# A change to a kernel

A Trainium2 kernel in raw Bass. Each change is traced through the code before it is run; then its result is given, and at the end why.

## The inputs

From the reference program:

~~~python
D_MODEL = 1024
BATCH = 1
SEQ = 1024
DEPTH = 1
DEC_BATCH = 8
DEC_SEQ = 1
PAST_LEN = 4096
PAGE_SIZE = 128
N_GROUPS = 4
W_GRP = D_MODEL // N_GROUPS
HEAD_DIM = 64
H_A = W_GRP // HEAD_DIM
H_C = W_GRP // HEAD_DIM
H_M = 4
HEAD_DIM_M = W_GRP // H_M
G_B = 4
GB_DIM = W_GRP // G_B
CHUNK = 128
QBLK = 128
C_PAIRS = ((128, 1), (512, 4), (2048, 16))
C_WIN = 2048
N_MEM = 256
N_BUCKETS = 32
MAX_DIST = 2048
CONV_W = 3
D_FF = ((8 * D_MODEL // 3 + 127) // 128) * 128
FORGET_BIAS_MEAN = 2.0
EPS = 1e-6
NEG = -1e30
PROJ_WIDTHS = (W_GRP, W_GRP, W_GRP, H_A, W_GRP, W_GRP, W_GRP, W_GRP, W_GRP, W_GRP)
D_IN = sum(PROJ_WIDTHS)
kernel_name = 'hybrid_fox_sgu_dilated_mem_decoder_step'
_drawn_inputs = setup_inputs
def setup_inputs(seed: int = 0) -> dict:
    key = jax.random.key(seed)
    ks = iter(jax.random.split(key, 40))
    def nrm(shape, scale=1.0):
        return scale * jax.random.normal(next(ks), shape, jnp.float32)
    n_pages = PAST_LEN // PAGE_SIZE
    n_used = DEC_BATCH * n_pages
    n_pool = n_used + (n_used + 3) // 4
    cw = min(C_WIN, PAST_LEN)
    page_table = jax.random.permutation(next(ks), n_pool)[:n_used].reshape(DEC_BATCH, n_pages).astype(jnp.int32)
    return {
        'x_prompt': nrm((BATCH, SEQ, D_MODEL)),
        'x_sample': nrm((DEC_BATCH, DEC_SEQ, D_MODEL)),
        'mem_prompt': nrm((BATCH, N_MEM, D_MODEL)),
        'cache_a_k': nrm((DEPTH, n_pool, PAGE_SIZE, H_A, HEAD_DIM)),
        'cache_a_v': nrm((DEPTH, n_pool, PAGE_SIZE, H_A, HEAD_DIM)),
        'cache_a_logf': jax.nn.log_sigmoid(FORGET_BIAS_MEAN + nrm((DEPTH, n_pool, PAGE_SIZE, H_A))),
        'cache_c_k': nrm((DEPTH, DEC_BATCH, cw, H_C, HEAD_DIM)),
        'cache_c_v': nrm((DEPTH, DEC_BATCH, cw, H_C, HEAD_DIM)),
        'cache_mem_k': nrm((DEPTH, DEC_BATCH, N_MEM, H_M, HEAD_DIM_M)),
        'cache_mem_v': nrm((DEPTH, DEC_BATCH, N_MEM, H_M, HEAD_DIM_M)),
        'state_ffn_conv': nrm((DEPTH, DEC_BATCH, CONV_W - 1, 2 * D_FF)),
        'page_table': page_table,
        'norm_mix': 1.0 + nrm((DEPTH, D_MODEL), 0.02),
        'w_in': nrm((DEPTH, D_MODEL, D_IN), D_MODEL ** -0.5),
        'b_forget': FORGET_BIAS_MEAN + nrm((DEPTH, H_A), 0.5),
        'qk_gain': 1.0 + nrm((DEPTH, 6, HEAD_DIM), 0.02),
        'w_spatial': nrm((DEPTH, G_B, CHUNK, CHUNK), CHUNK ** -0.5),
        'b_spatial': 1.0 + nrm((DEPTH, G_B, CHUNK), 0.1),
        'rel_bias': nrm((N_BUCKETS, H_C), 0.1),
        'norm_mem': 1.0 + nrm((DEPTH, D_MODEL), 0.02),
        'w_mem_kv': nrm((DEPTH, D_MODEL, 2 * W_GRP), D_MODEL ** -0.5),
        'norm_out': 1.0 + nrm((DEPTH, D_MODEL), 0.02),
        'w_out': nrm((DEPTH, D_MODEL, D_MODEL), D_MODEL ** -0.5),
        'norm_ffn': 1.0 + nrm((DEPTH, D_MODEL), 0.02),
        'w_up': nrm((DEPTH, D_MODEL, 2 * D_FF), D_MODEL ** -0.5),
        'conv_w': nrm((DEPTH, CONV_W, 2 * D_FF), CONV_W ** -0.5),
        'conv_b': nrm((DEPTH, 2 * D_FF), 0.02),
        'w_down': nrm((DEPTH, D_FF, D_MODEL), D_FF ** -0.5),
    }
def setup_inputs(seed=0):
    import zlib
    import numpy as np
    out = dict(_drawn_inputs(seed))
    spreads = {}
    factors = {'norm_mix': 2.825,
     'norm_mem': 2.837,
     'norm_out': 3.573,
     'norm_ffn': 2.936,
     'conv_b': 5.106}
    for name, (base, spread) in spreads.items():
        noise = np.random.default_rng([zlib.crc32(name.encode()), seed]).standard_normal(out[name].shape)
        drawn = base * np.exp(spread * noise) if base else spread * noise
        out[name] = jnp.asarray(drawn.astype(out[name].dtype))
    for name, factor in factors.items():
        out[name] = (out[name] * factor).astype(out[name].dtype)
    return out
~~~

## The kernel

This version passes the check below. Parts that the changes do not touch are left out, as marked.

~~~python
import math
import numpy as np
import concourse.bass as bass
from concourse import mybir
from concourse.alu_op_type import AluOpType as ALU
from contextlib import ExitStack
P = 128
DM, SEQ, NSAMP, NMEM = 1024, 1024, 8, 256
COLS = NSAMP + SEQ
KC = DM // P
NT = SEQ // P
WG, HD, NH = 256, 64, 4
# ... lines 13 to 72 left out
def build(nc, t):
# ... lines 74 to 78 left out
    with ctx:
# ... lines 80 to 117 left out
        qhl = at("qhl", [P, 2, SEQ], f32r, row2[2])[0]; khh = at("khh", [P, 2, SEQ], f32r, row2[3])[0]
# ... lines 119 to 193 left out
        def woh(d):
            return wohi0[:, :, :] if d == 0 else wohi[:, d % 2, :, :]
# ... lines 196 to 251 left out
        ps = ctx.enter_context(nc.psum_tensor("ps", [P, 8, 512], f32))
# ... lines 253 to 276 left out
        def S(name):
            if name not in sems:
                sems[name] = ctx.enter_context(nc.semaphore(name))
            return sems[name]
# ... lines 281 to 287 left out
        bank = {k: (6 if k[1] == "S" else (prompt_no[k] + 2 * (k[0] in (2, 3, 4))) % 4) for k in units}
        WID = [w for _, w in BLK] + [512]
# ... lines 290 to 307 left out
        TOK = [(t["mem"][0:P], P, 9), (t["mem"][P:2 * P], P, 10), (t["x_sample"], NSAMP, 0)] + \
# ... lines 309 to 521 left out
        def _(sp):
# ... lines 523 to 531 left out
            def x_load(i):
                c, w, kc, _ = xwhere(i)
# ... lines 534 to 548 left out
            def tok_load(i):
                src, n, _ = TOK[i]
# ... lines 551 to 728 left out
            sp.wait_ge(S("wo_split"), 1)
            sp.dma_start(wost(2)[:, :, :], t["w_outL"][DORD[2]]).then_inc(S("wgt_ld0"), 16)
            sp.wait_ge(S("wo_split"), 2)
# ... lines 732 to 766 left out
            for d in range(KC):
# ... lines 768 to 772 left out
                if 4 <= d + 3 < KC:
                    sp.wait_ge(S("wo_split"), d + 2)
# ... lines 775 to 929 left out
        def _(pe):
# ... lines 931 to 993 left out
            def qk(g):
# ... lines 995 to 1020 left out
                if two(H):
                    q0 = qtile(g) * P
                    for c in range(0, W, 512):
                        w = min(512, W - c)
                        out = ps[:, bank_ + c // 512, 0:w]
                        pe.matmul(out, qhl[:, p, q0:q0 + P], khh[:, p, c:c + w], start=True, stop=False)
                        i = pe.matmul(out, q1c[0:HD + 2, p, q0:q0 + P], klc[:, p, c:c + w], start=False, stop=True)
                else:
                    q_ = qhl if s < 4 else q1c
                    for a in range(2):
                        q0, c = a * 512 + (s % 4) * P, a * NMEM
                        out = ps[:, bank_, c:c + NMEM]
                        pe.matmul(out, q_[:, p, q0:q0 + P], khh[:, p, c:c + NMEM], start=True, stop=False)
# ... lines 1034 to 1098 left out
                    pe.sem_inc(S("z_done"), 1)
                if k == (0, 2):
                    gains()
                    page_transposes()
                if k == (0, 6):
                    page_sums()
                if k == (2, 1):
                    pe.wait_ge(S("forget"), 3)
                    pe.wait_ge(S("lft_cp"), 4)
                    pe.matmul(ps[:, 7, 0:32], ustr, lf[:, 0:32], start=True, stop=False)
                    pe.matmul(ps[:, 7, 0:32], ones, npre[:, :], start=False, stop=True).then_inc(S("csum_pe"), 1)
                if k == (2, 3):
                    pe.wait_ge(S("forget"), 4)
                    pe.transpose(ps[0:32, 7, 64:64 + P], fb[:, 0:32], ident).then_inc(S("csum_pe"), 1)
                if b == 2 and tt not in ("S", 0, 1):
                    sgu(tt - 2)
                if k == (3, "S"):
                    sgu(6)
                if k == (3, 0):
                    sgu(7)
            def tp(g):
                nb = nblk(g)
                T_.wait("s_exp", g + 1)
                T_.wait("s_eva", g)
                for j in range(min(nb, 4)):
                    i = pe.transpose(ps[:, 4, j * P:(j + 1) * P], lg[:, g % 2, j * P:(j + 1) * P], ident)
                i.then_inc(S("s_tpa"), 1)
                if nb > 4:
                    T_.wait("s_evb", big_to[g])
                    T_.wait("tail_cp", 2)
                    for j in range(4, nb):
                        i = pe.transpose(ps[:, 5, (j - 4) * P:(j - 3) * P], lg[:, g % 2, j * P:(j + 1) * P], ident)
                    i.then_inc(S("s_tpb"), 1)
            def pv_(g):
                H, s = divmod(g, NT)
                hp, nb = PAIR[H], nblk(g)
                T_.wait(f"v_ld{hp % 2}", 16 * (hp // 2 + 1))
                T_.wait("dve_set", 7)
                T_.wait("s_eva", g + 1)
                T_.wait("s_evb", big_to[g + 1])
                T_.wait("s_o", g)
                for j in range(nb):
                    if two(H):
                        i = pe.matmul(ps[:, 6, 0:HD + 1], pts[:, g % 2, j, :], vst[:, hp % 2, j, VCOL[H % 2]],
                                      start=(j == 0), stop=(j == nb - 1))
                    else:
                        a, m = divmod(j, 2)
                        i = pe.matmul(ps[:, 6, a * (HD + 1):(a + 1) * (HD + 1)], pts[:, g % 2, j, :], vst[:, hp % 2, m, VCOL[a]],
                                      start=(m == 0), stop=(m == 1))
                i.then_inc(S("s_pv"), 1)
            def v_sum(k):
                n, first, final = vset(k)
                T_.wait("dve_set", 7)
                T_.wait(f"vr_ld{k % 4}", v_total(k))
                T_.wait("e_act", 1 if k < 32 else 2 if k < NVA else 3 if n < 10 else 4)
                if first:
                    T_.wait("acc_cp", n)
                for q in range(4):
                    if k < NVA:
                        e_, v = sA[:, k // 8, 4 * (k % 8) + q, :], vring[:, k % 4, q, :]
                    else:
                        grp, c, b0 = cm[k - NVA]
                        nk = CROWS[c] if grp == DIL else P
                        e_, v = (sC if grp == DIL else sM)[0:nk, c, b0 + q, :], vring[0:nk, k % 4, q, :]
                    m = pe.matmul(ps[32 * q:32 * q + NH, 7, 0:WG], e_, v, start=first, stop=final)
                m.then_inc(S("v_used"), 1)
            def turn(x):
                tt = XT[x]
                T_.wait("o_scaled", x + 1)
                if x < 2:
                    T_.wait("s_nm", STEPS - 1 + x)
                if x == 2:
                    T_.wait("den_cp", 1)
                    T_.wait("s_o", STEPS)
                if x == 4:
                    T_.wait("s_eva", STEPS)
                if x > 2:
                    T_.wait("o_lo", (1, 2, 3, 5, 6, 8)[x - 3])
                r = NSAMP if tt == "S" else P
                for j in range(KC):
# ... lines 1179 to 1191 stand in the diff
                    prep(1, piece)
                mine = V_AT.get(g, ())
                late = [k for k in mine if any(vset(n)[1] for n in mine if n <= k)]
                for k in mine:
                    if k not in late:
                        v_sum(k)
                if g == STEPS - 6:
                    T_.wait("acc_cp", NSET)
                    T_.wait("esum", 3)
                    for x in range(3):
                        for h in range(NH):
# ... lines 1203 to 1208 stand in the diff
                    v_sum(k)
                if g in TURN_MAX:
                    i = TURN_MAX[g]
                    grp, a, b, bank_, c0 = GMAX[i]
                    T_.wait("pm", i + 1)
                    T_.wait("s_nm", g)
                    pe.transpose(ps[0:b - a, bank_, c0:c0 + P], small[:, grp, a:b], ident).then_inc(S("mx_pe"), 1)
                if g in SEND_MAX:
                    i = SEND_MAX[g]
                    grp, a, b, bank_, c0 = GMAX[i]
                    T_.wait("mx", i + 1)
                    T_.wait("s_nm", g)
                    pe.matmul(ps[:, bank_, c0 + P:c0 + P + b - a], mxb[0:b - a, :], ident[0:b - a, 0:b - a], start=True, stop=True)\
                        .then_inc(S("mx_pe"), 1)
                if STEPS - 1 <= g < STEPS + 1:
                    turn(g - STEPS + 1)
            def product(par, lhs_hi, lhs_lo, rhs_hi, rhs_lo, nk, before=None):
                for n in range(nk):
                    kc = n
                    if before:
                        before(n)
                        kc = DORD[n]
                    for ch in range(3):
                        out = ps[:, 3 * par + ch, 0:CH]
                        cs = slice(ch * CH, (ch + 1) * CH)
                        pe.matmul(out, lhs_hi(kc), rhs_hi(kc)[:, cs], start=(n == 0), stop=False)
                        pe.matmul(out, lhs_hi(kc), rhs_lo(kc)[:, cs], start=False, stop=False)
                        i = pe.matmul(out, lhs_lo(kc), rhs_hi(kc)[:, cs], start=False, stop=(n == nk - 1))
                return i
            def out_part(d, ch, turns={}):
                cs = OPART[ch]
                out = ps[:, 3 * d + ch, 0:cs.stop - cs.start]
                for kc in range(KC):
                    pe.matmul(out, woh(d)[:, kc, :], hhi[:, kc, cs], start=(kc == 0), stop=False)
                    pe.matmul(out, woh(d)[:, kc, :], hlo[:, kc, cs], start=False, stop=False)
                    m = pe.matmul(out, wolo[:, d, kc, :], hhi[:, kc, cs], start=False, stop=(kc == KC - 1))
# ... lines 1245 to 1252 stand in the diff
            out_part(1, 2, {3: 4})
            turn(5)
            pe.wait_ge(S("o_lo"), 5)
            out_part(0, 1, {1: 6, 5: 7})
            pe.wait_ge(S("o_lo"), 7)
            out_part(1, 1, {7: 8})
            pe.wait_ge(S("o_lo"), 9)
            out_part(0, 0).then_inc(S("out_pe"), 1)
            out_part(1, 0).then_inc(S("out_pe"), 1)
            for d in range(2, KC - 1):
                pe.wait_ge(S("wo_split"), d + 1)
                pe.wait_ge(S("x2_add"), d - 1)
                product(d % 2, lambda kc: woh(d)[:, kc, :], lambda kc: wolo[:, d % 2, kc, :],
                        lambda kc: hhi[:, kc, :], lambda kc: hlo[:, kc, :], KC).then_inc(S("out_pe"), 1)
            pe.wait_ge(S("wo_split"), KC)
            pe.wait_ge(S("x2_add"), KC - 2)
            for kc in range(KC):
                for ch in range(3):
                    out = ps[:, 5 + ch, 0:CH]
                    cs = slice(ch * CH, (ch + 1) * CH)
                    pe.matmul(out, wohi[:, 1, kc, :], hhi[:, kc, cs], start=(kc == 0), stop=False)
                    pe.matmul(out, wohi[:, 1, kc, :], hlo[:, kc, cs], start=False, stop=False)
                    m = pe.matmul(out, wolo[:, 1, kc, :], hhi[:, kc, cs], start=False, stop=(kc == KC - 1))
                m.then_inc(S("o_used"), 1)
            def seven(name, p, slot, lhs, rhs, first, before=None):
                for i in range(4):
                    if before:
                        pe.wait_ge(S("mv_lo"), before[i])
                    r_hi, r_lo = rhs(i)
                    for ch in range(2):
                        out = ps[:, 2 * slot + ch, 0:HC]
                        cs = slice(ch * HC, (ch + 1) * HC)
                        hi_, lo_ = uph[p % 2][:, lhs, i * P:(i + 1) * P], upl[p % 2][:, lhs, i * P:(i + 1) * P]
                        pe.matmul(out, hi_, r_hi[:, cs], start=(first and i == 0), stop=False, skip_group_check=not first)
                        pe.matmul(out, hi_, r_lo[:, cs], start=False, stop=False, skip_group_check=not first)
                        m = pe.matmul(out, lo_, r_hi[:, cs], start=False, stop=(i == 3), skip_group_check=not first)
                m.then_inc(S("p_done"), 1)
            half1, half2 = slice(0, H2), slice(H2, COLS)
            B11 = lambda i: (b11h[:, i, :], b11l[:, i, :])
            B21 = lambda i: (b21h[:, i, :], b21l[:, i, :])
            T1 = lambda i: (t1h[:, i, :], t1l[:, i, :])
            V = lambda i: (hhi[:, i, half1], hlo[:, i, half1])
            T3 = lambda i: (hhi[:, i, half2], hlo[:, i, half2])
            B22 = lambda i: (hhi[:, 4 + i, half1], hlo[:, 4 + i, half1])
            T4 = lambda i: (hhi[:, 4 + i, half2], hlo[:, 4 + i, half2])
            def p1(p):
                pe.wait_ge(S("st_lo"), 3 * p + 1)
                if p == 0:
                    pe.wait_ge(S("x2_add"), 7)
                else:
                    pe.wait_ge(S("c_sum"), 5 * (p - 2) + 4) if p >= 2 else pe.wait_ge(S("ms_cp"), 1)
                seven("P1", p, slotX[p], A11_, B11, True, (7,) * 4 if p == 0 else None)
            p1(0)
            for p in range(FT):
                f0 = p == 0
                pe.wait_ge(S("st_lo"), 3 * p + 2)
                if p:
                    pe.wait_ge(S("c_sum"), 5 * (p - 1) + 1)
                seven("P5", p, slotY[p], S1_, T1, True, (8,) * 4 if f0 else None)
                pe.wait_ge(S("st_lo"), 3 * p + 3)
                pe.wait_ge(S("copied"), 3 * p + 1)
                seven("P6", p, slotX[p], S2_, V, False, (9, 10, 12, 13) if f0 else None)
                if p:
                    pe.wait_ge(S("c_sum"), 5 * (p - 1) + 3)
                else:
                    pe.wait_ge(S("x2_add"), KC)
                seven("P2", p, slotW[p], A12_, B21, True, (14, 14, 14, 15) if f0 else None)
                if f0:
                    pe.wait_ge(S("stat"), KC)
                    for c in range(KC + 1):
                        a = slice(c, c + KC * (P - 1) + 1, KC) if c < KC else slice(COLS - P, COLS)
                        m = pe.matmul(ps[:, 6, c:c + 1], sacc[:, a], onesf[:, 0:1], start=True, stop=True)
                    m.then_inc(S("ms_pe"), 1)
                pe.wait_ge(S("copied"), 3 * p + 2)
                seven("P7", p, slotX[p], S3_, T3, False)
                if p + 1 < FT:
                    p1(p + 1)
                pe.wait_ge(S("copied"), 3 * p + 3)
                seven("P4", p, slotX[p], A22_, T4, False, (11, 16, 19, 21) if f0 else None)
                pe.wait_ge(S("c_sum"), 5 * p + 2)
# ... lines 1333 to 1362 left out
        def _(act):
# ... lines 1364 to 1375 left out
            def tok_square(i):
                _, n, c = TOK[i]
# ... lines 1378 to 1474 left out
            def first_hi(piece):
# ... lines 1476 to 1481 left out
                else:
                    act.activation(khh[HD:P, 0, a:a + n], z, ACT.Copy)
                    m = act.activation(khh[0:HD, 0, a:a + n], z, ACT.Copy)
# ... lines 1485 to 1488 left out
            def tail_hi():
                T_.wait("tail_cp", 2)
                act.activation(khh[HD:P, 0, FREE:SEQ], cut_tails[:, 0, :], ACT.Copy)
                act.activation(khh[0:HD, 0, FREE:SEQ], cut_tails[:, 0, :], ACT.Copy)
                act.activation(qhl[0:HD, 0, FREE:SEQ], cut_tails[:, 1, :], ACT.Copy, scale=gcol(0, 0))
                act.activation(q1c[0:HD, 0, FREE:SEQ], cut_tails[:, 1, :], ACT.Copy, scale=gcol(0, 0)).then_inc(S("tail_hi"), 1)
            def hi(H, piece):
                T_.wait("p_tp", PN[(H, piece)])
                i, p = int(piece[1]), H % 2
                if not two(H):
                    for a in range(2):
# ... lines 1500 to 1503 left out
                        else:
                            c, z = slice(a * NMEM, (a + 1) * NMEM), ps[r0:r0 + HD, 3, 0:NMEM]
                            act.activation(khh[HD:P, p, c], z, ACT.Copy)
                            m = act.activation(khh[0:HD, p, c], z, ACT.Copy)
# ... lines 1508 to 1514 left out
                else:
                    z = ps[r0:r0 + HD, pbank(H, piece), 0:512]
                    act.activation(khh[HD:P, p, c], z, ACT.Copy)
                    m = act.activation(khh[0:HD, p, c], z, ACT.Copy)
# ... lines 1519 to 1560 left out
            def w_out_hi(d):
# ... lines 1562 to 1564 left out
                act.activation(woh(d), wost(d)[:, :, :], ACT.Copy).then_inc(S("wo_hi"), 1)
# ... lines 1566 to 1828 left out
        def _(dve):
# ... lines 1830 to 1892 left out
                dve.tensor_tensor(kv, kv, qb[:, n // 8:n // 8 + 1, :].broadcast_to([P, 4, WG]), ALU.mult).then_inc(S("dve_chain"), 1)
# ... lines 1894 to 2089 left out
            def lo(H, piece):
                T_.wait("p_hi", PN[(H, piece)])
                i, p = int(piece[1]), H % 2
                if not two(H):
                    for a in range(2):
# ... lines 2095 to 2099 left out
                        else:
                            c = slice(a * NMEM, (a + 1) * NMEM)
                            m = dve.tensor_tensor(klc[0:HD, p, c], ps[r0:r0 + HD, 3, 0:NMEM], khh[0:HD, p, c].bitcast(f32),
# ... lines 2103 to 2110 left out
                else:
                    m = dve.tensor_tensor(klc[0:HD, p, c], ps[r0:r0 + HD, pbank(H, piece), 0:512], khh[0:HD, p, c].bitcast(f32),
                                          ALU.subtract)
                m.then_inc(S("p_lo"), 1)
            def first_lo(piece):
# ... lines 2116 to 2121 left out
                else:
                    m = dve.tensor_tensor(klc[0:HD, 0, a:a + n], z, khh[0:HD, 0, a:a + n].bitcast(f32), ALU.subtract)
                m.then_inc(S("p_lo"), 1)
            def tail_lo():
                T_.wait("tail_hi", 1)
                dve.tensor_tensor(klc[0:HD, 0, FREE:SEQ], cut_tails[:, 0, :], khh[0:HD, 0, FREE:SEQ].bitcast(f32), ALU.subtract)
# ... lines 2128 to 2183 left out
                dve.tensor_tensor(kv, kv, (qdil if grp == DIL else qb)[0:nk, b0:b0 + 4, :], ALU.mult).then_inc(S("dve_chain"), 1)
# ... lines 2185 to 2205 left out
            def w_out_lo(d):
                dve.wait_ge(S("wo_hi"), d + 1)
                dve.tensor_tensor(wolo[:, d % 2], wost(d)[:, :, :], woh(d).bitcast(f32), ALU.subtract)\
                    .then_inc(S("wo_split"), 1)
# ... lines 2210 to 2695 left out
        def _(pool):
# ... lines 2697 to 2837 left out
~~~

## The check

Each version is built for the chip and then run in the instruction-level simulator with its race detector on. The run must end, and the outputs must be finite and agree with the reference within bounds. A version can fail by a data race, a semaphore race, a deadlock, NaN or inf, wrong values, a read of memory that it has not written, or a refusal by the build. The simulator fills memory that was never written with NaN and refuses most reads of bytes that still belong to an earlier tile.

## Change 1, to the kernel above

~~~diff
--- before.py
+++ after.py
@@ -1179,13 +1179,20 @@
                     src = oS[:, j // 2, (j % 2) * P:(j % 2 + 1) * P] if tt == "S" else oN[:, tt, j * P:(j + 1) * P]
                     m = pe.transpose(OBANK(x, r)[:, j // 4, j % 4, :], src, ident[0:r, 0:r])
                 m.then_inc(S("ot_pe"), 1)
+            def idle_work(n):
+                for _ in range(n):
+                    pe.matmul(ps[:, 6, 264:512], khh[:, 0, 0:P], khh[:, 0, 0:248], start=True, stop=True)
             for g in range(STEPS + 3):
+                if g == 3:
+                    idle_work(12)
                 if 0 <= g - 2 < STEPS:
                     tp(g - 2)
                 H, s = divmod(g, NT)
                 piece = prep_piece(H, s)
                 if piece and g not in (0, 2):
                     prep(H + 1, piece)
+                if g == 2:
+                    idle_work(6)
                 if 0 < g < STEPS:
                     qk(g)
                 if g in (0, 2):
@@ -1203,6 +1210,8 @@
                             m = pe.matmul(ps[0:NSAMP, 7, 8 * x + h:8 * x + h + 1], small[:, x, 32 + h:64:NH], ones[:, 0:1],
                                           start=True, stop=True)
                     m.then_inc(S("samp_pe"), 1)
+                if g in (3, 5):
+                    idle_work(7 if g == 3 else 14)
                 if 0 <= g - 3 < STEPS:
                     pv_(g - 3)
                 for k in late:
@@ -1245,8 +1254,10 @@
                     if kc in turns:
                         turn(turns[kc])
                 return m
+            pe.wait_ge(S("wo_split"), 1)
+            for _ in range(9):
+                pe.matmul(ps[:, 4, 0:512], woh(0)[:, 0, :], woh(0)[:, 0:4, :].rearrange("p k c -> p (k c)"), start=True, stop=True)
             pe.wait_ge(S("s_exp"), STEPS)
-            pe.wait_ge(S("wo_split"), 1)
             pe.wait_ge(S("o_lo"), 2)
             out_part(0, 2, {1: 2, 6: 3})
             pe.wait_ge(S("wo_split"), 2)
~~~

### Trace

1. Hunks in order.
- `idle_work(n)`: matmuls into `ps[:, 6, 264:512]` (248 fp32 columns, bank 6) reading `khh[:, 0, 0:P]` and `khh[:, 0, 0:248]`. There is no wait and no increment. Calls: 12 at the top of g=3, 6 at g=2 before `qk(2)`.
- Second hunk: 7 at g=3 and 14 at g=5, both before `pv_(g - 3)`.
- Third hunk: `wo_split` ≥ 1 moves ahead of `s_exp` ≥ STEPS. Nine matmuls into `ps[:, 4, 0:512]` read `woh(0)`.

2. Operand legality. Stationary is 128×128 and moving is 248 or 512 columns. Outputs end at column 512, so each stays within one 2 KiB bank. `woh(0)` is `wohi0[:, :, :]`; its chunks 0 to 3 merge into 512 contiguous columns. All operands are SBUF, all outputs PSUM. Nothing illegal shows.

3. Are `khh[:, 0, 0:248]` bytes written by g=2? `qk(1)` ran at g=1. `H, s = divmod(g, NT)` gives head 0, and two query blocks of causal keys would span 256 columns; W is in left-out lines. Both partition halves are written by ACT, `khh[HD:P...]` before `khh[0:HD...]`, whose instruction precedes the signal. Could a later write hit them? `prep(H + 1, piece)` at g<8 targets parity 1; parity 0 returns with head 2, after the g=5 calls in queue order. The printed lines support the read, with W unseen.

4. Moved wait. PE already needed both conditions before `out_part(0, 2, ...)`, and nothing between them signals another engine, so no new cycle arises. `tp(STEPS-1)` waits `s_exp` ≥ STEPS anyway. `wo_split` = 1 follows `w_out_lo(0)`, which waited `wo_hi` ≥ 1, so `wohi0` is complete.

5. Bank 4 at the tail. `tp(STEPS-1)` writes it at g=STEPS+1. At g=STEPS+2 `pv_(STEPS-1)` waits `s_eva` ≥ STEPS, so those transposes have been evacuated. Turns 0 and 1 wait on `s_nm` for their banks, while turn 4, the one waiting `s_eva` ≥ STEPS, comes later in `out_part(1, 2, {3: 4})`. `out_part(1, 1, ...)` later targets bank 3·1+1=4 with `start=True`, in PE order. The nine matmuls leave nothing that is accumulated upon.

6. Bank 6 at g=2 and g=3. `pv_(0)` first runs at g=3 after both idle groups, so no attention output is being read. Earlier users include the `"S"` units, for which `bank` gives 6; their evacuation waits are left out.

7. Bank 6 at g=5. Preceding queue: g=4 runs, among others, `tp(2)`, `qk(4)`, `pv_(1)`. `pv_(1)` writes `ps[:, 6, 0:65]` and raises `s_pv` to 2. A reader then evacuates bank 6 and raises `s_o` to 2. The original next writer, `pv_(2)`, begins with `T_.wait("s_o", g)` = 2. The 14 new matmuls sit before that call. Does an earlier wait imply `s_o` ≥ 2?
- `tp(3)` waits `s_exp` ≥ 4 and `s_eva` ≥ 3. Those concern scores of step 3 and transposes of step 2, and `tp(2)` was issued before `pv_(1)`. Neither signal needs the output of `pv_(1)`.
- `nblk(3)` gives no printed `s_evb` path unless it exceeds 4 blocks.
- `qk(5)` waits are left out; it needs free score banks, which concerns `s_nm`, not `s_o`.
- `v_sum` waits concern `dve_set`, `vr_ld`, `e_act` and `acc_cp`.
No printed wait orders the new writes behind the reader of step 1.

8. Do disjoint columns, 0:65 against 264:512, save it? The Trainium skill's PSUM page says a TensorE write and a ScalarE or VectorE read collide on the same bank × 32-partition quadrant even at disjoint columns. The idle output covers all four quadrants, as does `ps[:, 6, 0:HD + 1]`. The first idle matmul can start directly after `qk(5)`, while step 1's output is being copied.

9. Accumulation bits: `start=True` clears bank 6, but `pv_(1)` is closed and `pv_(2)` restarts at j == 0. Values in columns 0:65 therefore stay right.

10. Weighing: the tail matmuls are closed by `s_eva` ≥ STEPS, and `khh` looks safe. The exposed place is g=5, where `idle_work(14)` overtakes the `s_o` wait guarding bank 6. An unseen wait in `qk(5)` could still cover it. The forecast is an unordered PSUM bank conflict.

Verdict before the run: it fails with a data race (chance of passing: 36 in 100).

### Result

The version failed with a data race.

~~~text
PsumBankConflict: PSUM bank conflict (core 0): DVE READ(ps) and the earlier PE WRITE(ps) both use PSUM bank 6, partitions 0-31, and nothing orders them: the earlier instruction is PE instruction #1300 and engine DVE is only synchronized with PE instructions through #1281.
Prior Instruction I-5213 :  PE Matmult out=[dt.float32@ps_set+3336:[[4096, 128], [1, 248]]] in=[dt.float32r@khh_74_set:[[2048, 128], [1, 248]], dt.float32r@khh_74_set:[[2048, 128], [1, 128]]] start_tensor_calc=True stop_tensor_calc=True tile_size=(128, 128) tile_position=(0, 0) 
Current Instruction I-17998 : DVE Reciprocal wait:S[s_pv]>=2 out=[dt.float32@rc_96_set+2:[[4, 128], [1, 1]]] in=[dt.float32@ps_set+3072:[[4096, 128], [1, 1]]]  update:S[dve_chain]++1
~~~

## Trying a fix

Step 7 found it: columns 264:512 of bank 6 start at `ps_set+3336`, PE #1300, from `idle_work(14)`. The DVE Reciprocal reads `pv_(1)`'s output at `ps_set+3072`, synchronized only through #1281. The idle calls need `pv_`'s `s_o` wait first.

~~~diff
--- before.py
+++ after.py
@@ -1212,4 +1212,5 @@
                     m.then_inc(S("samp_pe"), 1)
                 if g in (3, 5):
+                    T_.wait("s_o", g - 3)
                     idle_work(7 if g == 3 else 14)
                 if 0 <= g - 3 < STEPS:
~~~

At g=5 the wait is `s_o` ≥ 2, which `pv_(2)` already needs and which the readers of step 1 raise. The idle matmuls signal nobody, so waiting earlier adds no cycle. At g=3 the count is 0, as in `pv_(0)`. The remaining risk is a hidden conflict on bank 4 at the tail, where turn banks and readers are partly left out, but `s_eva` ≥ STEPS likely covers it. A pass is likely. Chance of passing: 84 in 100.

The patched version passed the check.

The pass confirms that `s_o` ≥ 2 before `idle_work(14)` closes the reported conflict; the patched version was not run on a chip. It cures the fault and keeps all the added matmuls, but gives up the overlap of those 14 with the reading of step 1's output. "The idle calls need" it is too wide: only the g=5 call does, and at g=3 the count is 0. That `s_eva` covers the tail was a guess at left-out lines.

## Why change 1 failed

The deciding rule is in the Trainium skill's PSUM page: two engines on one bank × 32-partition quadrant need ordering, whatever the columns. A chip would be harmed if they overlap: the page measured `PSUM_COLLISION`, status 1004 and mostly wrong data for colliding reads, at disjoint columns too. Before the change, the `T_.wait("s_o", g)` in `pv_` held PE's next write to bank 6 behind the reader.

The trace in hindsight. Steps 7 and 8 decided it, and both hold. Step 7 rested on the left-out waits of `qk(5)`; the message settles that none of them orders the read before the write. Step 3 relied on the unseen W, and step 6 on left-out evacuation waits. Step 3 also passed over `tail_hi`, which writes `khh` at parity 0 for head 0 from column `FREE` on, so head 2 is not the only later writer there; the value of `FREE` is left out. The patched version keeps the g=2 and g=3 calls and the nine tail matmuls, and the check raised no objection to them.

To carry over. When filler matmuls are inserted ahead of a function whose first lines wait for a PSUM bank's reader, check whether the filler writes that bank before the wait. Compare whole banks and quadrants, since separate columns give no protection.
